# A change to a kernel

A Trainium2 kernel in raw Bass. Each change is traced through the code before it is run; then its result is given, and at the end why.

## The inputs

From the reference program:

~~~python
D_MODEL = 1024
BATCH = 1
SEQ = 256
DEPTH = 1
DEC_BATCH = 1
DEC_SEQ = 64
PAST_LEN = 512
CHUNK = 64
HEAD_DIM = 64
MIX_DIM = D_MODEL
ATT_DIM = MIX_DIM // 2
N_HEADS = ATT_DIM // HEAD_DIM
N_KV_HEADS = max(1, N_HEADS // 4)
Q_PER_KV = N_HEADS // N_KV_HEADS
KV_DIM = N_KV_HEADS * HEAD_DIM
CONV_DIM = MIX_DIM - ATT_DIM
CONV_W = 3
WINDOW = 128
WIN_CHUNKS = WINDOW // CHUNK
IN_DIM = ATT_DIM + 2 * KV_DIM + 3 * CONV_DIM
SPLITS = (ATT_DIM, ATT_DIM + KV_DIM, ATT_DIM + 2 * KV_DIM,
          ATT_DIM + 2 * KV_DIM + CONV_DIM, ATT_DIM + 2 * KV_DIM + 2 * CONV_DIM)
N_EXPERTS = 32
TOP_K = 4
D_FF = D_MODEL
SWIGLU_LIMIT = 7.0
SWIGLU_ALPHA = 1.702
ROW_BLOCK = 128
EPS = 1e-6
NEG = -1e30
kernel_name = 'hybrid_swa_sink_shortconv_moe_stream_step'
_drawn_inputs = setup_inputs
def setup_inputs(seed: int = 0) -> dict:
    key = jax.random.key(seed)
    ks = jax.random.split(key, 19)
    win_cache = min(WINDOW, PAST_LEN)
    def nrm(k, shape, scale=1.0):
        return jax.random.normal(k, shape, jnp.float32) * scale
    return {
        'x_prompt': nrm(ks[0], (BATCH, SEQ, D_MODEL)),
        'x_sample': nrm(ks[1], (DEC_BATCH, DEC_SEQ, D_MODEL)),
        'cache_k': nrm(ks[2], (DEPTH, DEC_BATCH, win_cache, N_KV_HEADS, HEAD_DIM)),
        'cache_v': nrm(ks[3], (DEPTH, DEC_BATCH, win_cache, N_KV_HEADS, HEAD_DIM)),
        'state_conv': nrm(ks[4], (DEPTH, DEC_BATCH, CONV_W - 1, CONV_DIM)),
        'norm1_g': 1.0 + nrm(ks[5], (DEPTH, D_MODEL), 0.1),
        'w_in': nrm(ks[6], (DEPTH, D_MODEL, IN_DIM), D_MODEL ** -0.5),
        'q_norm_g': 1.0 + nrm(ks[7], (DEPTH, HEAD_DIM), 0.1),
        'k_norm_g': 1.0 + nrm(ks[8], (DEPTH, HEAD_DIM), 0.1),
        'sinks': nrm(ks[9], (DEPTH, N_HEADS), 1.0),
        'conv_w': nrm(ks[10], (DEPTH, CONV_W, CONV_DIM), CONV_W ** -0.5),
        'w_out': nrm(ks[11], (DEPTH, MIX_DIM, D_MODEL), MIX_DIM ** -0.5),
        'norm2_g': 1.0 + nrm(ks[12], (DEPTH, D_MODEL), 0.1),
        'w_router': nrm(ks[13], (DEPTH, D_MODEL, N_EXPERTS), D_MODEL ** -0.5),
        'b_router': nrm(ks[14], (DEPTH, N_EXPERTS), 0.01),
        'w_gu': nrm(ks[15], (DEPTH, N_EXPERTS, D_MODEL, 2 * D_FF), D_MODEL ** -0.5),
        'b_gu': nrm(ks[16], (DEPTH, N_EXPERTS, 2 * D_FF), 0.01),
        'w_down': nrm(ks[17], (DEPTH, N_EXPERTS, D_FF, D_MODEL), D_FF ** -0.5),
        'b_down': nrm(ks[18], (DEPTH, N_EXPERTS, D_MODEL), 0.01),
    }
def setup_inputs(seed=0):
    import zlib
    import numpy as np
    out = dict(_drawn_inputs(seed))
    spreads = {}
    factors = {'q_norm_g': 2.719, 'sinks': 8.0, 'b_gu': 8.0, 'b_down': 8.0}
    for name, (base, spread) in spreads.items():
        noise = np.random.default_rng([zlib.crc32(name.encode()), seed]).standard_normal(out[name].shape)
        drawn = base * np.exp(spread * noise) if base else spread * noise
        out[name] = __import__('jax').numpy.asarray(drawn.astype(out[name].dtype))
    for name, factor in factors.items():
        out[name] = (out[name] * factor).astype(out[name].dtype)
    return out
~~~

## The kernel

This version passes the check below. Parts that the changes do not touch are left out, as marked.

~~~python
import itertools
from contextlib import ExitStack
import concourse.bass as bass
from concourse import mybir
ALU = mybir.AluOpType
ACT = mybir.ActivationFunctionType
AX = mybir.AxisListType
F32 = mybir.dt.float32
F32R = mybir.dt.float32r
I32 = mybir.dt.int32
P = 128
CHUNK = 64
HEAD_DIM = 64
# ... lines 14 to 17 left out
CAP = 64
NO_LOGIT = 3.0e38
def hybrid_layer_kernel(nc, x_prompt, x_sample, cache_k, cache_v, state_conv, norm1_g, w_in, q_norm_g,
# ... lines 21 to 23 left out
    SEQ, D = x_prompt.shape[1:]
    DEC = x_sample.shape[1]
# ... lines 26 to 28 left out
    KV = NKV * HEAD_DIM
    ATT = NH * HEAD_DIM
    CONV = conv_w.shape[2]
    CW = conv_w.shape[1]
    WIN = cache_k.shape[2]
    NE = w_router.shape[2]
    FF = w_down.shape[2]
    KT = D // P
    FT = FF // P
    CT = CONV // P
    TOK = SEQ + DEC
    NT = 3
    TT = [(0, P), (P, P), (2 * P, DEC)]
    HALF = D // 2
# ... lines 43 to 47 left out
    PAIRS = NE // 2
    ROUNDS = -(-TOK // CAP)
    FLAT = 2 * FF
    GUC, DNC = KT, FT * D // FLAT
    CH = GUC + DNC
    FPC = FLAT // D
    RING = 17
# ... lines 55 to 58 left out
    with ctx:
# ... lines 60 to 75 left out
        def sem(name):
            return ctx.enter_context(nc.semaphore(name))
        ps = ctx.enter_context(nc.psum_tensor("ps", [P, 8, 512], F32))
# ... lines 79 to 85 left out
        ring = ring_region.put("ring", RING, FLAT)
# ... lines 87 to 98 left out
        b_dn = work_region.put("b_dn", D, rows=NE)
        he = work_region.put("he", FT, 2 * CAP)
        y_hi = work_region.put("y_hi", D, dt=F32R)
        y_lo = work_region.put("y_lo", D, dt=F32R)
        oh = work_region.put("oh", NT, 2, CAP)
        ohg = work_region.put("ohg", NT, 2, CAP)
        ohT = work_region.put("ohT", NT * P, dt=F32R)
# ... lines 106 to 108 left out
        he_last = work_region.put("he_last", FT, 2 * CAP, at=0)
        ohT_last = work_region.put("ohT_last", NT * P, dt=F32R, at=32768)
# ... lines 111 to 127 left out
        ident = sb("ident", [P, P])
        ones = sb("ones", [P, P])
        before = sb("before", [P, P])
# ... lines 131 to 160 left out
        most_i = sb("most_i", [P, 1], I32)
# ... lines 162 to 166 left out
        b_down_in, sink_in, router_in = sem("b_down_in"), sem("sink_in"), sem("router_in")
        vec_in, bias_in, ck_in, cv_in = (sem(n) for n in ("vec_in", "bias_in", "ck_in", "cv_in"))
        chunk_in = [sem(f"chunk_in{q}") for q in range(RING)]
        chunk_used = sem("chunk_used")
        kv_stored = sem("kv_stored")
        y_stored = sem("y_stored")
        zeroed, consts, eps_set, heads_set = sem("zeroed"), sem("consts"), sem("eps_set"), sem("heads_set")
        router_set, conv_pad = sem("router_set"), sem("conv_pad")
        x_sumsq, x_std, x_rstd, x_scaled = (sem(n) for n in ("x_sumsq", "x_std", "x_rstd", "x_scaled"))
        vec_turned, vec_ready = sem("vec_turned"), sem("vec_ready")
        x_turned, xnT_ready = sem("x_turned"), sem("xnT_ready")
        qk_done, qk_squared, head_ss, head_std, head_rstd, qk_ready = (sem(n) for n in (
            "qk_done", "qk_squared", "head_ss", "head_std", "head_rstd", "qk_ready"))
        v_done, v_ready = sem("v_done"), sem("v_ready")
        u_kept, conv_stored, wo_used = sem("u_kept"), sem("conv_stored"), sem("wo_used")
        bch_done, c_copied, u_ready, cv_step, conv_mixed = (sem(n) for n in (
            "bch_done", "c_copied", "u_ready", "cv_step", "conv_mixed"))
        sink_set, scores_done, smx_step, smx_neg, exp_done, probs_ready = (sem(n) for n in (
            "sink_set", "scores_done", "smx_step", "smx_neg", "exp_done", "probs_ready"))
        probs_turned, probsT_ready, att_done, att_mixed = (sem(n) for n in (
            "probs_turned", "probsT_ready", "att_done", "att_mixed"))
        k_turned, k_out_ready = sem("k_turned"), sem("k_out_ready")
        out_done, h_ready, h_sumsq, h_std, h_rstd, hn_ready = (sem(n) for n in (
            "out_done", "h_ready", "h_sumsq", "h_std", "h_rstd", "hn_ready"))
        h_turned, hT_ready, logits_done = sem("h_turned"), sem("hT_ready"), sem("logits_done")
        fold_set, parts_done, parts_copied = sem("fold_set"), sem("parts_done"), sem("parts_copied")
        router_scaled, counted = sem("router_scaled"), sem("counted")
        route, top_ready, gexp_done, sel_ready, ranked, rank_ready = (sem(n) for n in (
            "route", "top_ready", "gexp_done", "sel_ready", "ranked", "rank_ready"))
        counts_ready = sem("counts_ready")
        rows_moved, round_set = sem("rows_moved"), sem("round_set")
        gates_turned, gatesT_ready = sem("gates_turned"), sem("gatesT_ready")
        oh_ready, ohg_step, ohg_ready, oh_turned, gate_ready, ohT_ready = (sem(n) for n in (
# ... lines 200 to 213 stand in the diff
        V_BANK = 2
        SS_BANK = [6, 7]
        BCH_BANK = [3, 4, 5]
        SC = ps[:, 6:8, :].rearrange("p a (b k) -> p (a b) k", b=2)
        PT = ps[:, 0:2, :]
        AO = ps[:, 2, 0:256]
        KO = ps[:, 2, 256:512].rearrange("p (a n) -> p a n", a=2)
        OUT_BANK = [(3, 4), (5, 6)]
        OUT_LAST = [ps[0:DEC, 7, :], ps[DEC:2 * DEC, 2, :]]
        NTH_TILE = (0, 2, 1)
        LG_PARTS = [ps[:, bank, 0:P] for bank in (3, 6, 4)]
# ... lines 225 to 233 left out
        def by_feature(banks):
            return banks.rearrange("p a n -> p (a n)").rearrange("p (a f c) -> p a f c", a=2, c=2 * CAP)
        def gathered_banks(j):
            first = 4 if j < 2 else 2
            return ps[:, first:first + 2, :].rearrange("p a n -> p (a n)").rearrange("p (k c) -> p k c", c=2 * CAP)
        Y = ps[:, 2:4, :]
        OT = ps[:, 1, :]
        GT = ps[0:NE, 7, 0:NT * P]
# ... lines 242 to 248 stand in the diff
        for j in range(PAIRS + 1):
            for pair, chunks in ((j, range(GUC)), (j - 1, range(GUC, CH))):
# ... lines 251 to 263 stand in the diff
        for n, many in LOADS:
            N_LANDED[n % RING] += 1
            for a in range(many):
                LANDED[n + a] = (chunk_in[n % RING], 16 * N_LANDED[n % RING])
        for n in (ALL - 2, ALL - 1):
            N_LANDED[n % RING] += 1
            LANDED[n] = (chunk_in[n % RING], 16 * N_LANDED[n % RING])
        in_dram = w_in.rearrange("l (p k) n -> p (l k) n", p=P)
        def key_window(c):
            if c == SAMPLE:
                return 0, WIN + DEC
            first = max(0, c - WIN // CHUNK)
            return (first % 2) * CHUNK, (c + 1 - first) * CHUNK
        def features(part, f):
            m, a = f // (2 * FPC), f % (2 * FPC)
            first = part * FF + m * 2 * FPC * P + a
            return slice(first, first + 2 * FPC * (P - 1) + 1, 2 * FPC)
# ... lines 281 to 289 stand in the diff
                if at_start:
                    at_start()
                with eng.Fori(1, ROUNDS) as q:
                    if each_round:
                        each_round(q)
                    with eng.Fori(0, NE) as e:
                        have = eng.value_load(counts[0:1, bass.ds(e, 1)], min_val=0, max_val=TOK)
                        with eng.If(have > q * CAP):
                            n = eng.snap(n_reg, min_val=1, max_val=NE * ROUNDS)
                            step(n, e)
# ... lines 300 to 305 stand in the diff
            def load(e, c, many, slot):
                src = gu_dram[e, c // 2] if c < GUC else dn_dram[e, (c - GUC) // 2]
                sp.dma_start(ring[:, slot:slot + many, :].rearrange("p a n -> p (a n)"),
                             src[:, c % 2 * FLAT:(c % 2 + many) * FLAT]).then_inc(chunk_in[slot], 16)
            for t in range(2):
                sp.dma_start(x[:, t, :], x_prompt[0, t * P:(t + 1) * P, :]).then_inc(x_in[t], 16)
            sp.dma_start(x[0:DEC, 2, :], x_sample[0]).then_inc(x_in[2], 16)
            for k in range(0, KT, 2):
                sp.dma_start(w_qkv[:, k:k + 2, :], in_dram[:, k:k + 2, 0:QKV]).then_inc(wqkv_in[k // 2], 16)
            sp.dma_start(ck_nat[:, :], cache_k[0, 0].rearrange("t h d -> t (h d)")).then_inc(ck_in, 16)
            sp.dma_start(cv_nat[:, :], cache_v[0, 0].rearrange("t h d -> t (h d)")).then_inc(cv_in, 16)
            sp.dma_start(sink_row[:, :], sinks.to_broadcast([P, NH])).then_inc(sink_in, 16)
            sp.dma_start(w_chc[:, :, :], in_dram[:, :, QKV + CONV:IN_DIM]).then_inc(wch_in, 16)
            sp.dma_start(w_b[:, :, :], in_dram[:, :, QKV:QKV + CONV]).then_inc(wb_in, 16)
# ... lines 320 to 325 left out
            for first, many in LOADS:
                for n in range(first, first + many):
                    if n == FREE_SLOTS:
                        sp.wait_ge(v_done, 1)
                    if n == QKV_SLOTS:
                        for q in range(2 * FF // (4 * P)):
                            sp.dma_start(b_guT[:, :, 4 * q:4 * q + 4],
                                         b_gu[0].rearrange("e (q p a) -> q p e a", p=P, a=4)[q]).then_inc(bias_in, 16)
                        sp.wait_ge(bch_done, 3 * CT)
                    if BCH_SLOTS <= n < BCH_SLOTS + MIX // 2 - 1:
                        sp.wait_ge(wo_used, n - BCH_SLOTS + 1)
                    if n == BCH_SLOTS + MIX // 2 - 1:
                        sp.wait_ge(out_done, 2 * NT)
                        sp.wait_ge(u_kept, 2)
                if first + many > RING:
# ... lines 341 to 356 stand in the diff
                sp.dma_start(out_rows, x[:, 0:2, :]).then_inc(y_stored, 16)
                sp.dma_start(y_sample[0], x[0:DEC, 2, :]).then_inc(y_stored, 16)
                sp.wait_ge(y_stored, 16 * 6)
            def again(n, e):
                sp.wait_ge(chunk_used, n * CH + ALL - CH)
                for c in range(0, CH, 2):
                    load(e, c, 2, c)
            further_rounds(sp, again, at_end=store_again)
            sp.wait_ge(y_stored, 16 * 4)
            sp.wait_ge(kv_stored, 6 * 16)
            sp.wait_ge(conv_stored, 4 * 16)
        @block.gpsimd
        def _(pool):
            pool.memset(ident[:, :], 0.0).then_inc(zeroed, 1)
            pool.memset(ones[:, :], 1.0).then_inc(zeroed, 1)
            pool.wait_ge(zeroed, 2)
            pool.affine_select(out=ident[:, :], in_=ident[:, :], compare_op=ALU.not_equal, fill=1.0,
                               base=0, pattern=[[-1, P]], channel_multiplier=1).then_inc(consts, 1)
            pool.affine_select(out=before[:, :], in_=ones[:, :], compare_op=ALU.is_gt, fill=0.0,
                               base=0, pattern=[[1, P]], channel_multiplier=-1).then_inc(consts, 1)
            pool.iota(row_ids[:, :], pattern=[[1, CAP]], base=1, channel_multiplier=0,
# ... lines 378 to 384 stand in the diff
            pool.dma_start(rows_of(new_k_sample)[0:roll, :], ck_nat[DEC:WIN, :]).then_inc(kv_stored, 16)
            pool.wait_ge(cv_in, 16)
            pool.dma_start(rows_of(new_v_sample)[0:roll, :], cv_nat[DEC:WIN, :]).then_inc(kv_stored, 16)
            pool.wait_ge(v_ready, 2)
            pool.dma_start(w_rt[:, :, :], w_router.rearrange("l (k p) e -> p (l k) e", p=P)).then_inc(router_in, 16)
            pool.dma_start(g2[:, :].rearrange("p (m a) -> p m a", a=2),
                           norm2_g.rearrange("l (m p a) -> p (l m) a", a=2, p=P)).then_inc(router_in, 16)
            pool.dma_start(b_rt[:, :], b_router.to_broadcast([P, NE])).then_inc(router_in, 16)
            pool.dma_start(rows_of(new_v_prompt), v_nat[:, 1, :]).then_inc(kv_stored, 16)
            pool.dma_start(rows_of(new_v_sample)[roll:WIN, :], v_nat[0:DEC, 2, :]).then_inc(kv_stored, 16)
# ... lines 395 to 402 stand in the diff
            pe.wait_ge(consts, 3)
            for i in range(9):
                mm(ps[:, 7, 0:P], ident[:, :], ident[:, :], start=True, stop=True)
            for t, (_, n) in enumerate(TT):
                pe.wait_ge(x_scaled, t + 1)
                per = KT // len(XT_BANK[t])
                for k in range(KT):
                    out = ps[:, XT_BANK[t][k // per], (k % per) * n:(k % per + 1) * n]
                    last = nc.tensor.transpose(out, hn[0:n, t, k:D:KT], ident[0:n, 0:n])
                last.then_inc(x_turned, 1)
            def turn_vectors():
                pe.wait_ge(xnT_ready, len(TT) + 2)
                pe.wait_ge(vec_in, 16 * 7)
                nc.tensor.transpose(ps[:, B_VEC, 0:NV], vec_rows[:, :], ident[0:NV, 0:NV]).then_inc(vec_turned, 1)
                pe.wait_ge(ck_in, 16)
                nc.tensor.transpose(ps[:, B_VEC, P:2 * P], ck_nat[:, :], ident[:, :]).then_inc(vec_turned, 1)
# ... lines 419 to 426 left out
            for i in range(1 + QT):
                for k in range(KT):
# ... lines 429 to 431 left out
                    cols = w_qkv[:, k, ATT:ATT + KV] if i == 0 else w_qkv[:, k, (i - 1) * P:i * P]
# ... lines 433 to 482 left out
            def attend(c):
# ... lines 484 to 491 left out
                for i, (tile, k0, k1) in enumerate(parts):
                    for jp, g in itertools.product(range(2), range(NKV)):
                        cols = slice(g * HEAD_DIM, (g + 1) * HEAD_DIM)
# ... lines 495 to 555 left out
            def turn_h(t, out, tiles=range(KT)):
                _, n = TT[t]
# ... lines 558 to 560 left out
            def logit_parts(t):
                _, n = TT[t]
# ... lines 563 to 568 left out
            def logits(t):
                _, n = TT[t]
# ... lines 571 to 579 left out
            def ranks_last():
# ... lines 581 to 583 left out
                for t in range(NT):
                    last = mm(COUNTS, ones[:, :], sel[:, t, :], start=(t == 0), stop=(t == NT - 1),
                              skip_group_check=True)
                last.then_inc(counted, 1)
            def gather(j, half, tiles=range(NT), experts=2, some=slice(None)):
                out = gathered_banks(j)
                for k in range(half * KT // 2, (half + 1) * KT // 2)[some]:
                    for t in tiles:
                        last = mm(out[:, k, 0:experts * CAP], hn[:, t, tile_features(k)],
                                  oh[:, t, 0:experts, :].rearrange("p s c -> p (s c)"),
                                  start=(t == 0 and k % (KT // 2) == 0), stop=(t == tiles[-1]), skip_group_check=True)
                return last
# ... lines 596 to 643 left out
            def gate_up(j, k):
                first, second = NTH[(2 * j, k)], NTH[(2 * j + 1, k)]
                for n in (first, second):
                    pe.wait_ge(*LANDED[n])
                for n in range(FLAT // 512):
                    cols = slice(n * 512, (n + 1) * 512)
                    even = mm(gu_banks(j)[0:CAP, n, :], xT[j % 2][:, k, 0:CAP], ring[:, first % RING, cols],
                              start=(k == 0), stop=(k == KT - 1))
                    odd = mm(gu_banks(j)[CAP:P, n, :], xT[j % 2][:, k, CAP:P], ring[:, second % RING, cols],
# ... lines 653 to 655 left out
            def down(j, m, hid=he, out=Y):
                first, second = NTH[(2 * j, GUC + m)], NTH[(2 * j + 1, GUC + m)]
                for n in (first, second):
                    pe.wait_ge(*LANDED[n])
                for a in range(FPC):
                    for half in range(2):
                        f = FPC * m + a
                        cols = slice(a * D + half * HALF, a * D + (half + 1) * HALF)
                        even = mm(out[0:CAP, half, :], hid[:, f, 0:CAP], ring[:, first % RING, cols],
                                  start=(f == 0), stop=(f == FT - 1))
                        odd = mm(out[CAP:P, half, :], hid[:, f, CAP:P], ring[:, second % RING, cols],
                                 start=(f == 0), stop=(f == FT - 1))
                even.then_inc(chunk_used, 1)
                odd.then_inc(chunk_used, 1)
            def turn_gu(told, banks):
                for part, copied in enumerate((g_copied, u_copied)):
                    pe.wait_ge(copied, told)
# ... lines 673 to 676 left out
            def turn_oh(told):
                pe.wait_ge(ohg_ready, told)
                for t in range(NT):
                    last = nc.tensor.transpose(OT[:, t * P:(t + 1) * P], ohg[:, t, :, :].rearrange("p s c -> p (s c)"),
                                               ident[:, :])
                last.then_inc(oh_turned, 1)
            def scatter(j, u):
                t, half = u // 2, u % 2
                cols = slice(half * HALF, (half + 1) * HALF)
                for y in (y_hi, y_lo):
                    last = mm(ps[:, half, :], ohT[:, t * P:(t + 1) * P], y[:, cols],
                              start=(y is y_hi), stop=(y is y_lo and j != BIASED), skip_group_check=True)
                if j == BIASED:
# ... lines 690 to 702 stand in the diff
                    pe.wait_ge(gatesT_ready, 1)
                if j >= 2:
                    pe.wait_ge(u_biased, j)
# ... lines 706 to 722 stand in the diff
                        if k == 1:
                            pe.wait_ge(ohT_ready, j - 1)
# ... lines 725 to 736 stand in the diff
                                pe.wait_ge(u_biased, 1)
                        gather(j + 1, (k - 3) // 2).then_inc(gathered, 1)
                if j == 0:
                    continue
                pe.wait_ge(he_ready, j)
                if j + 1 < PAIRS:
                    pe.wait_ge(xT_front, j + 2)
                    pe.wait_ge(xT_back, j + 2)
# ... lines 745 to 752 stand in the diff
                        if j == 1:
                            pe.wait_ge(u_biased, 1)
                        else:
# ... lines 756 to 786 stand in the diff
                down(L, m, he_last, Y_LAST)
                if m == 0:
                    pe.wait_ge(ohT_ready, L)
                    turn_oh(PAIRS)
                else:
# ... lines 792 to 810 stand in the diff
                for half in range(2):
                    gather(PAIRS, half, experts=1).then_inc(gathered, 1)
                turn_oh(n + PAIRS)
                pe.wait_ge(xT_front, n + PAIRS)
                pe.wait_ge(xT_back, n + PAIRS)
                GU = gu_banks(PAIRS)
                for k in range(GUC):
                    pe.wait_ge(chunk_in[k // 2 * 2], n * 16 + 16 * N_LANDED[k // 2 * 2])
                    for c in range(FLAT // 512):
                        last = mm(GU[0:CAP, c, :], xT[0][:, k, 0:CAP], ring[:, k, c * 512:(c + 1) * 512],
                                  start=(k == 0), stop=(k == KT - 1))
                    last.then_inc(chunk_used, 1)
                turn_gu(n + PAIRS, GU)
                pe.wait_ge(he_ready, n + PAIRS)
                for m in range(DNC):
                    pe.wait_ge(chunk_in[GUC + m // 2 * 2], n * 16 + 16 * N_LANDED[GUC + m // 2 * 2])
                    for a in range(FPC):
                        for half in range(2):
                            f = FPC * m + a
                            last = mm(Y[0:CAP, half, :], he[:, f, 0:CAP],
                                      ring[:, GUC + m, a * D + half * HALF:a * D + (half + 1) * HALF],
                                      start=(f == 0), stop=(f == FT - 1))
                    last.then_inc(chunk_used, 1)
                pe.wait_ge(ohT_ready, n + PAIRS)
                pe.wait_ge(yl_ready, n + PAIRS)
                for u in range(2 * NT):
                    t, half = u // 2, u % 2
                    if u >= 2:
                        pe.wait_ge(added, n * 2 * NT + ADDED_LATE + u - 1)
                    for y in (y_hi, y_lo):
# ... lines 841 to 847 stand in the diff
            rows = vec_rows
            act.dma_start(g1[:, :], norm1_g.rearrange("l (p k) -> (l p) k", p=P)).then_inc(g1_in, 16)
            act.wait_ge(eps_set, 1)
            A(smx[:, 0, 0:1], eps[:, :], ACT.Sqrt).then_inc(warm, 1)
            act.dma_start(rows[V_CONV:V_CONV + CW * CT, :],
                           conv_w.rearrange("l w (c p) -> (l w c) p", p=P)).then_inc(vec_in, 16)
            for g in range(2):
                half = slice(g * HEAD_DIM, (g + 1) * HEAD_DIM)
                act.dma_start(rows[V_QG:V_QG + 1, half], q_norm_g).then_inc(vec_in, 16)
                act.dma_start(rows[V_KG:V_KG + 1, half], k_norm_g).then_inc(vec_in, 16)
            act.dma_start(rows[V_STATE:V_G2, :],
                           state_conv.rearrange("l b r (c p) -> (l b r c) p", p=P)).then_inc(vec_in, 16)
            act.dma_start(rows[V_G2:NV, :], norm2_g.rearrange("l (k p) -> (l k) p", p=P)).then_inc(vec_in, 16)
# ... lines 861 to 869 left out
            A(hn[0:DEC, 2, :], x[0:DEC, 2, :], ACT.Copy, scale=st[0:DEC, 2, 2:3]).then_inc(x_scaled, 1)
            def square_head(i):
                act.wait_ge(qk_done, i + 1)
                A(qk_sq[:, i, :], ps[:, QK_BANK[i], 0:TOK], ACT.Square).then_inc(qk_squared, 1)
# ... lines 874 to 925 left out
            def square_h(t):
                _, n = TT[t]
# ... lines 928 to 932 left out
            def root_h(t):
                _, n = TT[t]
# ... lines 935 to 937 left out
            def scale_h(t):
                _, n = TT[t]
                act.wait_ge(h_rstd, NTH_TILE.index(t) + 1)
                A(hn[0:n, t, :], x[0:n, t, :], ACT.Copy, scale=st[0:n, 2, t:t + 1]).then_inc(hn_ready, 1)
            def copy_parts(t):
                _, n = TT[t]
# ... lines 944 to 961 left out
            nc.scalar.copy(hT[:, 0:KT // 2, :], TURNED_HALF[0]).then_inc(hT_ready, 1)
# ... lines 963 to 970 left out
            def copy_g(banks):
                nc.scalar.copy(gu_sb[:, 0:FF], banks[:, 0:2, :].rearrange("p a n -> p (a n)")).then_inc(g_copied, 1)
            def sigmoid(told, j):
                act.wait_ge(g_ready, told)
                A(xT[j % 2][:, :, :], ge[:, :, :], ACT.Sigmoid, scale=ALPHA).then_inc(sig_ready, 1)
            def scale_y(told, rows):
                act.wait_ge(gate_ready, told)
# ... lines 978 to 980 left out
            for j in range(PAIRS):
                if j == 0:
                    act.wait_ge(gates_turned, 1)
                    nc.scalar.copy(gatesT[:, :], GT).then_inc(gatesT_ready, 1)
                if j >= 1:
                    sigmoid(j, j - 1)
                if j >= 2:
                    act.wait_ge(chunk_used, used_up_to(2 * j - 3, CH - 1))
                    act.wait_ge(scattered, 2 * NT * (j - 2))
                    scale_y(j - 1, Y)
                act.wait_ge(chunk_used, used_up_to(2 * j + 1, GUC - 1))
# ... lines 992 to 1017 stand in the diff
                copy_g(gu_banks(PAIRS))
                sigmoid(n + PAIRS, PAIRS)
                act.wait_ge(chunk_used, n * CH + ALL)
                scale_y(n + PAIRS, Y)
            further_rounds(act, again)
        @block.vector
        def _(dve):
# ... lines 1025 to 1032 left out
            for q in range(P // NE):
                part = slice(q * NE, (q + 1) * NE)
                V.tensor_copy(fold[part, :], ident[part, part]).then_inc(fold_set, 1)
            V.memset(gates[DEC:P, NT - 1, :], 0.0).then_inc(router_set, 1)
            V.memset(sel[DEC:P, NT - 1, :], 0.0).then_inc(router_set, 1)
            V.memset(uT[:, :, 0:CW - 1], 0.0).then_inc(conv_pad, 1)
            def scale_x(t):
                _, n = TT[t]
# ... lines 1041 to 1153 left out
            def add_h(t, half):
                _, n = TT[t]
                cols = slice(half * HALF, (half + 1) * HALF)
# ... lines 1157 to 1159 left out
            def invert_h(t):
                _, n = TT[t]
# ... lines 1162 to 1168 left out
            def choose(t):
                _, n = TT[t]
# ... lines 1171 to 1242 left out
            def move_xT(j, tiles):
                n = len(range(KT)[tiles])
                return V.tensor_tensor(xT[j % 2][:, tiles, :], gathered_banks(j)[:, tiles, :],
                                       g2[:, tiles].unsqueeze(2).to_broadcast([P, n, 2 * CAP]), ALU.mult)
            def copy_xT(told, j, half):
                dve.wait_ge(gathered, 2 * told - 1 + half)
                move_xT(j, slice(half * KT // 2, (half + 1) * KT // 2)).then_inc((xT_front, xT_back)[half], 1)
            def copy_u(banks):
                V.tensor_copy(gu_sb[:, FF:FLAT], banks[:, 2:4, :].rearrange("p a n -> p (a n)")).then_inc(u_copied, 1)
            def gate_and_up(told, banks, e, experts=2):
# ... lines 1253 to 1259 left out
                dve.wait_ge(gu_turned, 2 * told - 1)
                biased(0, ge).then_inc(g_biased, 1)
                dve.wait_ge(g_biased, told)
                V.tensor_scalar(ge[:, :, :], ge[:, :, :], LIMIT, None, ALU.min).then_inc(g_ready, 1)
                dve.wait_ge(gu_turned, 2 * told)
                biased(1, ue).then_inc(u_biased, 1)
                dve.wait_ge(u_biased, told)
                V.tensor_scalar(ue[:, :, :], ue[:, :, :], LIMIT, -LIMIT, ALU.min, ALU.max).then_inc(u_clipped, 1)
            def hidden(told, j, to=he):
                sg = xT[j % 2]
                dve.wait_ge(sig_ready, told)
                V.tensor_tensor(sg[:, :, :], ge[:, :, :], sg[:, :, :], ALU.mult).then_inc(gs_ready, 1)
                dve.wait_ge(u_clipped, told)
                dve.wait_ge(gs_ready, told)
                V.scalar_tensor_tensor(out=to[:, :, :], in0=ue[:, :, :], scalar=1.0, in1=sg[:, :, :],
                                       op0=ALU.add, op1=ALU.mult).then_inc(he_ready, 1)
            def split_yl(told, rows):
                dve.wait_ge(yh_ready, told)
                V.scalar_tensor_tensor(out=y_lo[:, :], in0=rows.rearrange("p a n -> p (a n)"),
                                       scalar=gate_row[:, 0:1], in1=y_hi[:, :],
                                       op0=ALU.mult, op1=ALU.subtract).then_inc(yl_ready, 1)
            def add_rows(base, u, bank):
                t, half = u // 2, u % 2
                _, m = TT[t]
                cols = slice(half * HALF, (half + 1) * HALF)
                dve.wait_ge(scattered, base + u + 1)
                V.tensor_tensor(x[0:m, t, cols], ps[0:m, bank, :], x[0:m, t, cols], ALU.add).then_inc(added, 1)
            dve.wait_ge(kv_stored, 6 * 16)
            dve.wait_ge(first_gathered, 1)
# ... lines 1289 to 1295 stand in the diff
                    mark(2 * j + 2).then_inc(oh_ready, 1)
                if j == 0:
                    finish_routing()
                if j == 1:
                    dve.wait_ge(bias_in, 4 * 16)
                    gate_and_up(1, gu_banks(0), 0)
                if j >= 1:
                    if j >= 2:
                        dve.wait_ge(chunk_used, used_up_to(2 * j - 3, CH - 1))
                    hidden(j, j - 1)
                if j >= 2:
                    dve.wait_ge(gate_ready, j - 1)
                    dve.wait_ge(scattered, 2 * NT * (j - 2))
# ... lines 1309 to 1320 left out
                dve.wait_ge(chunk_used, used_up_to(2 * j + 1, GUC - 1))
# ... lines 1322 to 1324 left out
                if j >= 1:
                    gate_and_up(j + 1, gu_banks(j), 2 * j)
                    dve.wait_ge(scattered, 2 * NT * (j - 1))
# ... lines 1328 to 1330 left out
                    split_ohT(j, ohT)
            dve.wait_ge(oh_turned, PAIRS - 1)
            mark_gates(PAIRS, NE - 2)
            hidden(PAIRS, PAIRS - 1, he_last)
            dve.wait_ge(gate_ready, PAIRS - 1)
            dve.wait_ge(scattered, 2 * NT * (PAIRS - 2))
# ... lines 1337 to 1354 stand in the diff
                V.memset(smx[:, 0, 2:3], 0.0)
            def again(n, e):
                dve.wait_ge(added, n * 2 * NT + ADDED_LATE)
                dve.wait_ge(oh_turned, n + PAIRS - 1)
                mark(e, 1).then_inc(oh_ready, 1)
                mark_gates(n + PAIRS, e, 1)
                for half in range(2):
                    copy_xT(n + PAIRS, PAIRS, half)
                split_ohT(n + PAIRS, ohT)
                dve.wait_ge(chunk_used, n * CH + ALL - DNC)
# ... lines 1365 to 1371 left out
            further_rounds(dve, again, next_round, at_start=lambda: dve.wait_ge(y_stored, 16 * 4),
                           at_end=lambda: V.memset(smx[:, 0, 1:2], 0.0).then_inc(y_ready, 1))
# ... lines 1374 to 1394 left out
~~~

## The check

Each version is built for the chip and then run in the instruction-level simulator with its race detector on. The run must end, and the outputs must be finite and agree with the reference within bounds. A version can fail by a data race, a semaphore race, a deadlock, NaN or inf, wrong values, a read of memory that it has not written, or a refusal by the build. The simulator fills memory that was never written with NaN and refuses most reads of bytes that still belong to an earlier tile. The race detector takes semaphore waits and drains, with what follows from them, as order. Queue order serves between TensorE's matmuls and transposes, except in the row-tile case below; on another engine it does not order a compute instruction's write after an earlier compute instruction's read, whatever the distance. It also counts as data races, when nothing orders them, two engines on one PSUM bank and 32-partition quadrant, reads included; two matmuls from different row tiles of one tiling mode into one bank and quadrant; and two Pool instructions in which different Q7 cores both read or both write the same 16 partitions, the cores being counted from each operand's start partition. A wait on an engine's compute instruction covers its earlier compute instructions. Most reads of SBUF or PSUM bytes last written under another tensor's name are refused, padding included.

## Change 1, to the kernel above

~~~diff
--- before.py
+++ after.py
@@ -200,14 +200,16 @@
             "oh_ready", "ohg_step", "ohg_ready", "oh_turned", "gate_ready", "ohT_ready"))
         gathered, xT_front, xT_back = sem("gathered"), sem("xT_front"), sem("xT_back")
         first_gathered, xT_first = sem("first_gathered"), sem("xT_first")
-        hn_padded, x_padded = sem("hn_padded"), sem("x_padded")
-        last_in, front_down, front_yh, front_yl, front_added = (sem(n) for n in (
-            "last_in", "front_down", "front_yh", "front_yl", "front_added"))
+        hn_padded = sem("hn_padded")
+        last_in, front_down, front_yh, front_yl = (sem(n) for n in ("last_in", "front_down", "front_yh", "front_yl"))
         g_copied, u_copied, gu_turned = sem("g_copied"), sem("u_copied"), sem("gu_turned")
         g_biased, g_ready, u_biased, u_clipped, sig_ready, gs_ready, he_ready = (sem(n) for n in (
             "g_biased", "g_ready", "u_biased", "u_clipped", "sig_ready", "gs_ready", "he_ready"))
         yh_ready, yl_ready = sem("yh_ready"), sem("yl_ready")
         scattered, last_but_one, added, y_ready = (sem(n) for n in ("scattered", "last_but_one", "added", "y_ready"))
+        rows_joined = sem("rows_joined")
+        left_out = [sem(f"left_out{t}") for t in range(NT)]
+        right_out = [sem(f"right_out{t}") for t in range(NT)]
         B_VEC = 2
         XT_BANK = [(0, 1), (2, 3), (4,)]
         QK_BANK = [5, 3, 4, 0, 1]
@@ -242,7 +244,7 @@
         Y_LAST = ps[:, 4:6, :]
         LAST_BANK = [0, 2, 6, 3, 7, 1]
         BIASED = 6
-        ADDED_LATE = 2 * NT * (PAIRS - 2) - 4
+        ADDED_LATE = 2 * NT * (PAIRS - 2) - 2 * NT
         gu_dram = w_gu.rearrange("l e (m p a) f -> (l e) m p (a f)", a=2, p=P)
         dn_dram = w_down.rearrange("l e (m p a) n -> (l e) m p (a n)", a=2 * FPC, p=P)
         IN_USE, ORDER = [], []
@@ -251,13 +253,14 @@
                 if 0 <= pair < PAIRS:
                     IN_USE += [(2 * pair + s, c) for c in chunks for s in range(2)]
                     ORDER += [(2 * pair + s, c + a) for c in chunks[::2] for s in range(2) for a in range(2)]
-        ALL, FINE = len(ORDER), 4 * GUC + 4
+        ALL, EARLY, FINE = len(ORDER), 3 * GUC, 4 * GUC + 4
+        ORDER[:EARLY] = IN_USE[:EARLY]
         ORDER[ALL - FINE:] = IN_USE[ALL - FINE:]
         NTH = {ec: n for n, ec in enumerate(ORDER)}
         def used_up_to(e, c):
             return IN_USE.index((e, c)) + 1
-        LOADS = []
-        for n in range(0, ALL - FINE, 2):
+        LOADS = [(n, 1) for n in range(EARLY)]
+        for n in range(EARLY, ALL - FINE, 2):
             LOADS += [(n, 2)] if n % RING < RING - 1 else [(n, 1), (n + 1, 1)]
         LOADS += [(n, 1) for n in range(ALL - FINE, ALL - 2)]
         LANDED, N_LANDED = {}, [0] * RING
@@ -281,9 +284,12 @@
         def tile_features(k):
             first = k // 2 * 2 * P + k % 2
             return slice(first, first + 2 * P - 1, 2)
-        def further_rounds(eng, step, each_round=None, at_start=None, at_end=None):
+        def most_rows(eng):
             eng.wait_ge(counts_ready, 2)
-            top = eng.value_load(most_i[0:1, 0:1], min_val=0, max_val=TOK)
+            return eng.value_load(most_i[0:1, 0:1], min_val=0, max_val=TOK)
+        def further_rounds(eng, step, each_round=None, at_start=None, at_end=None, top=None):
+            if top is None:
+                top = most_rows(eng)
             with eng.If(top > CAP):
                 n_reg = eng.alloc_register("n_block_" + str(eng.engine).split(".")[-1])
                 eng.reg_mov(n_reg, 1)
@@ -300,6 +306,7 @@
                             eng.reg_add(n_reg, n_reg, 1)
                 if at_end:
                     at_end()
+        out_rows = y_prompt[0].rearrange("(t p) d -> p t d", p=P)
         block = ctx.enter_context(nc.Block())
         @block.sync
         def _(sp):
@@ -341,16 +348,19 @@
                     sp.wait_ge(chunk_used, max(used_up_to(*ORDER[n - RING]) for n in range(max(RING, first), first + many)))
                 load(*ORDER[first], many, first % RING)
             sp.wait_ge(chunk_used, max(used_up_to(*ORDER[n - RING]) for n in (ALL - 2, ALL - 1)))
-            for a in range(FPC):
+            for half in range(2):
+                cols = slice(half * HALF, (half + 1) * HALF)
                 for n in (ALL - 2, ALL - 1):
                     e, c = ORDER[n]
-                    first = (c - GUC) % 2 * FLAT + a * D
-                    sp.dma_start(ring[:, n % RING, a * D:(a + 1) * D], dn_dram[e, (c - GUC) // 2][:, first:first + D]
-                                 ).then_inc((chunk_in[n % RING], last_in)[a], 16)
-            out_rows = y_prompt[0].rearrange("(t p) d -> p t d", p=P)
-            for t in range(2):
-                sp.wait_ge(added, 2 * NT * (PAIRS - 2) + t + 1)
-                sp.dma_start(out_rows[:, t, HALF:D], x[:, t, HALF:D]).then_inc(y_stored, 16)
+                    first = (c - GUC) % 2 * FLAT
+                    rows = dn_dram[e, (c - GUC) // 2][:, first:first + FLAT].rearrange("p (a n) -> p a n", n=D)
+                    sp.dma_start(ring[:, n % RING, :].rearrange("p (a n) -> p a n", n=D)[:, :, cols], rows[:, :, cols]
+                                 ).then_inc((chunk_in[n % RING], last_in)[half], 16)
+            sp.wait_ge(right_out[0], 1)
+            sp.dma_start(out_rows[:, 0, HALF:D], x[:, 0, HALF:D]).then_inc(y_stored, 16)
+            sp.wait_ge(right_out[2], 1)
+            sp.wait_ge(left_out[2], 1)
+            sp.dma_start(y_sample[0], x[0:DEC, 2, :]).then_inc(y_stored, 16)
             def store_again():
                 sp.wait_ge(y_ready, 1)
                 sp.wait_ge(y_stored, 16 * 4)
@@ -378,7 +388,6 @@
                       allow_small_or_imprecise_dtypes=True).then_inc(consts, 1)
             pool.wait_ge(consts, 3)
             pool.memset(hn[DEC:P, NT - 1, :], 0.0).then_inc(hn_padded, 1)
-            pool.memset(x[DEC:P, NT - 1, :], 0.0).then_inc(x_padded, 1)
             roll = WIN - DEC
             rows_of = lambda a: a[0, 0].rearrange("t h d -> t (h d)")
             pool.wait_ge(ck_in, 16)
@@ -395,8 +404,6 @@
             pool.wait_ge(k_out_ready, 2)
             pool.dma_start(rows_of(new_k_prompt), k_out[:, 0, :]).then_inc(kv_stored, 16)
             pool.dma_start(rows_of(new_k_sample)[roll:WIN, :], k_out[0:DEC, 1, :]).then_inc(kv_stored, 16)
-            pool.wait_ge(counts_ready, 2)
-            pool.dma_start(b_dn[:, :], b_down[0]).then_inc(b_down_in, 16)
         @block.tensor
         def _(pe):
             mm = nc.tensor.matmul
@@ -690,13 +697,6 @@
                     last = mm(ps[:, half, :], gatesT[:, t * P:(t + 1) * P], b_dn[:, cols], start=False, stop=True,
                               skip_group_check=True)
                 last.then_inc(scattered, 1)
-            def keep_left():
-                pe.wait_ge(added, 2 * NT * (PAIRS - 2))
-                pe.wait_ge(u_biased, PAIRS)
-                pe.wait_ge(x_padded, 1)
-                for t in range(NT):
-                    mm(ps[:, LAST_BANK[2 * t], :], ident[:, :], x[:, t, 0:HALF], start=True, stop=False,
-                       skip_group_check=True)
             for j in range(PAIRS):
                 pe.wait_ge(*((xT_front, j + 1) if j else (xT_first, 1)))
                 if j == 1:
@@ -706,17 +706,30 @@
                 for k in range(GUC):
                     if j == 0 and k == 2:
                         pe.wait_ge(xT_front, 1)
-                    if k == (KT // 2 if j == 0 else 0):
+                    if j == 0 and k == 4:
+                        pe.wait_ge(xT_first, 2)
+                    if k == (5 if j == 0 else 0):
                         pe.wait_ge(xT_back, j + 1)
                     gate_up(j, k)
                     if j == 0:
                         if k == 0:
                             gather(0, 0, (1,), some=slice(2, 4)).then_inc(gathered, 1)
                         if k == 1:
-                            gather(0, 1, (0, 2), some=slice(2, 4))
-                            gather(0, 1, (1,)).then_inc(gathered, 1)
+                            gather(0, 1, (1,), some=slice(0, 2)).then_inc(first_gathered, 1)
+                        if k == 2:
+                            pe.wait_ge(xT_first, 2)
+                            gather(0, 1, some=slice(2, 4)).then_inc(gathered, 1)
+                        if k == 3:
+                            pe.wait_ge(oh_ready, 2)
+                            gather(1, 0, some=slice(0, 2))
                         if k == 4:
+                            gather(1, 0, some=slice(2, 3))
                             turn_gates()
+                        if k == 5:
+                            gather(1, 0, some=slice(3, 4)).then_inc(gathered, 1)
+                            gather(1, 1, some=slice(0, 1))
+                        if k == 6:
+                            gather(1, 1, some=slice(1, 4)).then_inc(gathered, 1)
                     if j == 1 and k == 1:
                         turn_gu(1, gu_banks(0))
                     if k in (1, 3, 5) and j >= 2:
@@ -725,12 +738,12 @@
                             pe.wait_ge(yl_ready, j - 1)
                             if j - 2 == BIASED:
                                 pe.wait_ge(gatesT_ready, 1)
-                                pe.wait_ge(b_down_in, 16)
+                                pe.wait_ge(b_down_in, 16 * (NE // 8))
                         else:
                             pe.wait_ge(added, 2 * NT * (j - 2) + k - 1)
                         scatter(j - 2, k - 1)
                         scatter(j - 2, k)
-                    if k in (3, 5) and j + 1 < PAIRS:
+                    if k in (3, 5) and 1 <= j < PAIRS - 1:
                         if k == 3:
                             pe.wait_ge(oh_ready, j + 2)
                             if j == 1:
@@ -745,8 +758,6 @@
                 else:
                     pe.wait_ge(yl_ready, j - 1)
                 for m in range(DNC):
-                    if j == PAIRS - 1 and m == DNC - 1:
-                        keep_left()
                     down(j - 1, m)
                     if m == 0:
                         turn_gu(j + 1, gu_banks(j))
@@ -756,31 +767,29 @@
                             pe.wait_ge(added, 2 * NT * (j - 1))
                         turn_oh(j)
             L = PAIRS - 1
-            def scatter_last(y, to, half, start, stop):
+            def scatter_last(y, to, half, start, told=None):
                 for t in range(NT):
                     last = mm(ps[:, LAST_BANK[2 * t + half], :], to[:, t * P:(t + 1) * P],
-                              y[:, half * HALF:(half + 1) * HALF], start=start and t < 2, stop=stop,
+                              y[:, half * HALF:(half + 1) * HALF], start=start, stop=told is scattered,
                               skip_group_check=True)
-                    if stop:
-                        last.then_inc(scattered, 1)
-                return last
-            def down_last():
+                    if told:
+                        last.then_inc(told, 1)
+            def down_last(half):
                 first, second = ALL - 2, ALL - 1
-                for n in (first, second):
-                    pe.wait_ge(*LANDED[n])
+                if half == 0:
+                    for n in (first, second):
+                        pe.wait_ge(*LANDED[n])
+                else:
+                    pe.wait_ge(last_in, 32)
                 for a in range(FPC):
-                    if a == FPC - 1:
-                        pe.wait_ge(last_in, 32)
-                    for half in range(2):
-                        f = FT - FPC + a
-                        cols = slice(a * D + half * HALF, a * D + (half + 1) * HALF)
-                        even = mm(Y_LAST[0:CAP, half, :], he_last[:, f, 0:CAP], ring[:, first % RING, cols],
-                                  start=False, stop=(f == FT - 1))
-                        odd = mm(Y_LAST[CAP:P, half, :], he_last[:, f, CAP:P], ring[:, second % RING, cols],
-                                 start=False, stop=(f == FT - 1))
-                        if a == FPC - 1:
-                            even.then_inc((front_down, chunk_used)[half], 1)
-                            odd.then_inc((front_down, chunk_used)[half], 1)
+                    f = FT - FPC + a
+                    cols = slice(a * D + half * HALF, a * D + (half + 1) * HALF)
+                    even = mm(Y_LAST[0:CAP, half, :], he_last[:, f, 0:CAP], ring[:, first % RING, cols],
+                              start=False, stop=(f == FT - 1))
+                    odd = mm(Y_LAST[CAP:P, half, :], he_last[:, f, CAP:P], ring[:, second % RING, cols],
+                             start=False, stop=(f == FT - 1))
+                even.then_inc((front_down, chunk_used)[half], 1)
+                odd.then_inc((front_down, chunk_used)[half], 1)
             pe.wait_ge(he_ready, PAIRS)
             pe.wait_ge(u_biased, PAIRS)
             for m in range(DNC - 1):
@@ -792,19 +801,18 @@
                     if m == 1:
                         pe.wait_ge(yl_ready, L)
                         pe.wait_ge(ohT_ready, PAIRS)
-                    if m == 2:
-                        mm(ps[:, LAST_BANK[5], :], ident[:, :], x[:, 2, HALF:D], start=True, stop=False,
-                           skip_group_check=True)
-                    scatter_last(y_hi, ohT, m - 1, m == 2, False)
-                    last = scatter_last(y_lo, ohT, m - 1, False, False)
-            last.then_inc(last_but_one, 1)
-            down_last()
+                        pe.wait_ge(added, 2 * NT * (PAIRS - 2))
+                    scatter_last(y_hi, ohT, m - 1, True)
+                    scatter_last(y_lo, ohT, m - 1, False, last_but_one)
+            top = most_rows(pe)
+            down_last(0)
+            down_last(1)
             for half in range(2):
                 pe.wait_ge((front_yh, yh_ready)[half], (1, PAIRS)[half])
-                scatter_last(y_hi, ohT_last, half, False, False)
+                pe.wait_ge(rows_joined, NT * (half + 1))
+                scatter_last(y_hi, ohT_last, half, False)
                 pe.wait_ge((front_yl, yl_ready)[half], (1, PAIRS)[half])
-                scatter_last(y_lo, ohT_last, half, False, True)
-            pe.wait_ge(front_added, NT + 1)
+                scatter_last(y_lo, ohT_last, half, False, scattered)
             def again(n, e):
                 pe.wait_ge(added, n * 2 * NT + ADDED_LATE)
                 pe.wait_ge(oh_ready, n + PAIRS)
@@ -841,7 +849,11 @@
                         last = mm(ps[:, half, :], ohT[0:CAP, t * P:(t + 1) * P],
                                   y[0:CAP, half * HALF:(half + 1) * HALF], start=(y is y_hi), stop=(y is y_lo))
                     last.then_inc(scattered, 1)
-            further_rounds(pe, again)
+            def results_out():
+                for t in range(NT):
+                    pe.wait_ge(left_out[t], 1)
+                    pe.wait_ge(right_out[t], 1)
+            further_rounds(pe, again, at_start=results_out, top=top)
         @block.scalar
         def _(act):
             A = nc.scalar.activation
@@ -992,26 +1004,33 @@
                 if j >= 1:
                     act.wait_ge(he_ready, j)
                 copy_g(gu_banks(j))
+                if j == 3:
+                    for q in range(NE // 8):
+                        act.dma_start(b_dn[8 * q:8 * q + 8, :], b_down[0, 8 * q:8 * q + 8, :]).then_inc(b_down_in, 16)
             sigmoid(PAIRS, PAIRS - 1)
             act.wait_ge(chunk_used, used_up_to(NE - 3, CH - 1))
             act.wait_ge(scattered, 2 * NT * (PAIRS - 2))
             scale_y(PAIRS - 1, Y)
             act.wait_ge(gate_ready, PAIRS)
-            act.wait_ge(last_but_one, 1)
+            act.wait_ge(last_but_one, 2 * NT)
             act.wait_ge(front_down, 2)
             A(y_hi[:, 0:HALF], Y_LAST[:, 0, :], ACT.Copy, scale=gate_row[:, 0:1]).then_inc(front_yh, 1)
             act.wait_ge(chunk_used, ALL)
             A(y_hi[:, HALF:D], Y_LAST[:, 1, :], ACT.Copy, scale=gate_row[:, 0:1]).then_inc(yh_ready, 1)
-            for t, (_, n) in enumerate(TT):
-                act.wait_ge(scattered, 2 * NT * (PAIRS - 2) + t + 1)
-                nc.scalar.copy(x[0:n, t, 0:HALF], ps[0:n, LAST_BANK[2 * t], :]).then_inc(front_added, 1)
-            act.wait_ge(front_added, 2)
-            act.dma_start(y_prompt[0].rearrange("(t p) d -> p t d", p=P)[:, :, 0:HALF], x[:, 0:2, 0:HALF]
-                          ).then_inc(y_stored, 16)
-            act.wait_ge(scattered, 2 * NT * (PAIRS - 1))
-            nc.scalar.copy(x[0:DEC, 2, HALF:D], ps[0:DEC, LAST_BANK[5], :]).then_inc(front_added, 1)
-            act.wait_ge(front_added, 4)
-            act.dma_start(y_sample[0], x[0:DEC, 2, :]).then_inc(y_stored, 16)
+            def copy_out(u, told):
+                half, t = u // NT, u % NT
+                _, n = TT[t]
+                cols = slice(half * HALF, (half + 1) * HALF)
+                act.wait_ge(scattered, 2 * NT * (PAIRS - 2) + u + 1)
+                nc.scalar.copy(x[0:n, t, cols], ps[0:n, LAST_BANK[2 * t + half], :]).then_inc(told, 1)
+            copy_out(0, left_out[0])
+            copy_out(1, left_out[1])
+            copy_out(NT + 1, right_out[1])
+            act.wait_ge(left_out[0], 1)
+            act.wait_ge(left_out[1], 1)
+            act.dma_start(out_rows[:, :, 0:HALF], x[:, 0:2, 0:HALF]).then_inc(y_stored, 16)
+            act.wait_ge(right_out[1], 1)
+            act.dma_start(out_rows[:, 1, HALF:D], x[:, 1, HALF:D]).then_inc(y_stored, 16)
             def again(n, e):
                 act.wait_ge(scattered, n * 2 * NT + 2 * NT * (PAIRS - 2))
                 act.wait_ge(chunk_used, n * CH + ALL - DNC)
@@ -1289,7 +1308,10 @@
             move_xT(0, slice(0, 2)).then_inc(xT_first, 1)
             dve.wait_ge(gathered, 1)
             move_xT(0, slice(2, 4)).then_inc(xT_front, 1)
-            copy_xT(1, 0, 1)
+            dve.wait_ge(first_gathered, 2)
+            move_xT(0, slice(4, 6)).then_inc(xT_first, 1)
+            dve.wait_ge(gathered, 2)
+            move_xT(0, slice(6, 8)).then_inc(xT_back, 1)
             for j in range(PAIRS):
                 if j + 1 < PAIRS:
                     dve.wait_ge(gathered, 2 * (j + 1))
@@ -1337,18 +1359,28 @@
             split_yl(PAIRS - 1, Y)
             dve.wait_ge(yl_ready, PAIRS - 1)
             split_ohT(PAIRS, ohT_last)
+            for u in range(2 * NT):
+                half, t = u // NT, u % NT
+                _, n = TT[t]
+                bank = ps[0:n, LAST_BANK[2 * t + half], :]
+                dve.wait_ge(last_but_one, u + 1)
+                V.tensor_tensor(bank, bank, x[0:n, t, half * HALF:(half + 1) * HALF], ALU.add).then_inc(rows_joined, 1)
             dve.wait_ge(gate_ready, PAIRS)
-            dve.wait_ge(last_but_one, 1)
             for half in range(2):
                 dve.wait_ge((front_yh, yh_ready)[half], (1, PAIRS)[half])
                 cols = slice(half * HALF, (half + 1) * HALF)
                 V.scalar_tensor_tensor(out=y_lo[:, cols], in0=Y_LAST[:, half, :], scalar=gate_row[:, 0:1],
                                        in1=y_hi[:, cols], op0=ALU.mult, op1=ALU.subtract
                                        ).then_inc((front_yl, yl_ready)[half], 1)
-            for t, (_, n) in enumerate(TT[:2]):
-                dve.wait_ge(scattered, 2 * NT * (PAIRS - 2) + NT + t + 1)
-                V.tensor_tensor(x[0:n, t, HALF:D], ps[0:n, LAST_BANK[2 * t + 1], :], x[0:n, t, HALF:D], ALU.add
-                                ).then_inc(added, 1)
+            def copy_out(u, told):
+                half, t = u // NT, u % NT
+                _, n = TT[t]
+                cols = slice(half * HALF, (half + 1) * HALF)
+                dve.wait_ge(scattered, 2 * NT * (PAIRS - 2) + u + 1)
+                V.tensor_copy(x[0:n, t, cols], ps[0:n, LAST_BANK[2 * t + half], :]).then_inc(told, 1)
+            copy_out(2, left_out[2])
+            copy_out(NT, right_out[0])
+            copy_out(NT + 2, right_out[2])
             def next_round(q):
                 V.tensor_scalar(row_ids[:, :], row_ids[:, :], float(CAP), None, ALU.add).then_inc(round_set, 1)
                 dve.wait_ge(round_set, q)
~~~

### Trace

1. Hunks, in order.
   - Semaphores: `x_padded` and `front_added` go. `rows_joined`, `left_out[3]` and `right_out[3]` arrive, a net of five.
   - `ADDED_LATE` goes from 80 to 78.
   - `ORDER[:24]` becomes `IN_USE[:24]`, and the first 24 loads are single.
   - `most_rows` is split out of `further_rounds`; `out_rows` moves up.
   - SP: the last two chunks load by column half, and three waits and two stores replace the old ones.
   - Pool: the `x` padding memset and the `b_dn` DMA go.
   - PE: `keep_left` goes, and the pair 0 and 1 gathers (banks 4, 5) are respread. `scatter_last` and `down_last` are rewritten over banks 0,2,6,3,7,1 and 4,5. `results_out` is added.
   - ACT: four `b_dn` DMAs at j == 3, and new output copies.
   - DVE: pair 0 is moved in four pieces, six in-place PSUM adds are added, and there are new output copies.

2. Ring order. KT=8, GUC=8, DNC=4, CH=12, PAIRS=16, ALL=384, FINE=36. `IN_USE[:24]` is 16 chunks of pair 0 and c=0..3 of experts 2 and 3. The old `ORDER[16:24]` holds (2,0),(2,1),(3,0),(3,1),(2,2),(2,3),(3,2),(3,3), the same set. So ORDER stays a permutation. `ORDER[24:26]` is (2,4),(2,5), so the first double load starts on an even c. At n=17 the wait is `used_up_to(*ORDER[0])`, which is 1; at n=24 it covers ORDER[7] and ORDER[8]. LANDED and N_LANDED follow LOADS, and the further rounds use N_LANDED. Nothing is off.

3. Does a single load wait for less on first use of slots 0 to 16? Each `if n == ...` wait is keyed to its own n and stands before the load. A double load had also taken the wait of n+1. The exact overlap of slots with the older tensors is in left-out lines. The printed waits are written per slot, and no printed line contradicts them.

4. Last chunks. ORDER[382]=(30,11) and ORDER[383]=(31,11), slots 8 and 9. `first` is 3 % 2 * 2048 = 2048, and the DRAM row has 4*1024 columns, so the slice ends at 4096. Half 0 increments `chunk_in`, half 1 `last_in` to 32. `down_last(0)` waits LANDED and reads columns a*D+0..511 for a=0,1; `down_last(1)` waits `last_in, 32`. Reads match loads. `front_down` reaches 2 after both left accumulations, `chunk_used` reaches 384 after the right ones.

5. Pair 0 gathers. The half-1 tiles sit in bank 5. The old code at k=1 gathered (0,2) only for tiles 6,7 and then t=1 for all, so tiles 4,5 of (0,2) were gathered earlier, with the start at tile 4.
   - k=1 now finishes tiles 4,5 and sets `first_gathered` to 2; DVE then reads bank 5.
   - Does PE write bank 5 during that read? At k=2 `pe.wait_ge(xT_first, 2)` precedes `gather(0, 1, some=slice(2, 4))`, which closes it.
   - Tiles 6,7 have no start matmul. Their bits were cleared by tile 4's start, so t=0 overwrites and t=1,2 add.
   - gate_up reads tiles 4,5 after `xT_first` 2, and tiles 6,7 after `xT_back` 1, waited at k=5.

6. Pair 1 gathers use banks 4,5 too. Bank 4 is written at k=3, after `xT_front` 1 was waited at k=2 and `xT_first` 2. Bank 5 is first written at k=5, after `xT_back` 1. `oh_ready` 2 comes from `mark(2)`, which stands behind `gathered` 2, set at k=2. `gathered` 3 and 4 come at k=5 and 6, and all four tiles of each half are covered (0:2, 2:3, 3:4; then 0:1, 1:4).
   Does `turn_gates` at k=4 now wait for something behind `gathered` 3? DVE's printed order is mark, then `finish_routing()`, with the copies later. The body is left out; no printed cycle exists.

7. Removed `keep_left` carried waits for `added` 84 and `u_biased` 16. `turn_oh(15)` writes bank 1, and `pe.wait_ge(added, 2 * NT * (j - 1))` gives 84 there. `u_biased` PAIRS is waited again before `down(L, ...)`. At m=1 `added` 84, `yl_ready` L and `ohT_ready` PAIRS are waited. These cover banks 0 and 1, the Y reads in 2 and 3, the OT read in bank 1, and the turned values in 6 and 7.

8. In-place joins. For u=0..5, half=u//3 and t=u%3 give banks 0,6,7,2,3,1. PE's y_lo scatters increment `last_but_one` in that same order. DVE touches bank 0 at 1 while PE goes on to 6, and no later PE write to these banks precedes `rows_joined` 3 or 6. Each add has one PSUM input, one SBUF input and fp32 output, which is legal.
   Does the following `start=False` matmul keep the joined value? The Trainium skill's PSUM page says VectorE writes leave the has_written bits alone and a matmul accumulates onto engine data where the bit is set. The y_hi scatter had `start=True` and set those columns, so it adds.
   Is DVE's read of x ordered after its earlier adds? PE waited `added` 84 before `last_but_one`, so it is. Rows 64..127 of tile 2 get no addend and are never copied out, so the removed padding is not missed.

9. y_hi and y_lo overwrites. ACT waits `last_but_one` 6. DVE waited 6 in the last join. PE's reads for pair 14 are over. ACT reads bank 4 after `front_down` 2 while PE writes bank 5. DVE reads bank 4 after `front_yh`.

10. Output copies. `scattered` goes from 84 to 90 in the order u=0..5. ACT takes u=0,1,4 (banks 0,6,3), DVE u=2,3,5 (banks 7,2,1). Every piece is copied once, and each bank has had its y_lo write. The x overwrite follows the join read through `rows_joined`, PE and `scattered`. Stores: ACT left of tiles 0,1 and right of tile 1; SP right of tile 0 and the sample, behind both of its semaphores. Four stores give `y_stored` 64, which SP awaits.

11. Further rounds. At n=1, n*6+78 is 84, the true count of `added`; u=2 waits 85, the first add of that round. DVE starts behind `y_stored` 64, PE behind all six copy semaphores. `scattered` 90 matches ACT's wait. `most_rows(pe)` waits `counts_ready` itself, and the returned value is passed as `top`.

12. `b_dn`. ACT issues four DMAs at j=3 behind `he_ready` 3; DVE's `finish_routing` precedes its first `hidden`. Rows 0..31 are all covered. The reader at j=8 waits 16*4=64. Older users of those bytes are in left-out lines, but the issue point lies well past routing.

13. Weighing. No fault appears in the printed lines. The residual risks are first-use slot overlap under single loads, and the older contents of `b_dn`. The riskiest new access is DVE's in-place add into banks that PE accumulates into afterwards, closed by `pe.wait_ge(rows_joined, NT * (half + 1))` and by the has_written rule. The forecast is a pass.

Verdict before the run: it passes the check (chance of passing: 83 in 100).

### Result

The version passed the check. It also gave the right result on a Trainium2 chip.

## Why change 1 passed

A near version failed with a data race:

~~~text
PsumBankConflict: PSUM bank conflict (core 0): DVE READ(ps) and the earlier PE WRITE(ps) both use PSUM bank 5, partitions 0-31, and nothing orders them: the earlier instruction is PE instruction #441 and engine DVE is only synchronized with PE instructions through #431.
Prior Instruction I-1230 :  PE Matmult out=[dt.float32@ps_set+2816:[[4096, 128], [1, 128]]] in=[dt.float32@oh_63_set+128:[[384, 128], [1, 128]], dt.float32@hn_set+1792:[[3072, 128], [2, 128]]] start_tensor_calc=False stop_tensor_calc=False tile_size=(128, 128) tile_position=(0, 0) 
[cut]
~~~

From that version to this one:

~~~diff
--- before.py
+++ after.py
@@ -709,5 +709,5 @@
                     if j == 0 and k == 4:
                         pe.wait_ge(xT_first, 2)
-                    if k == (6, 4, 0)[min(j, 2)]:
+                    if k == (5 if j == 0 else 0):
                         pe.wait_ge(xT_back, j + 1)
                     gate_up(j, k)
@@ -718,4 +718,5 @@
                             gather(0, 1, (1,), some=slice(0, 2)).then_inc(first_gathered, 1)
                         if k == 2:
+                            pe.wait_ge(xT_first, 2)
                             gather(0, 1, some=slice(2, 4)).then_inc(gathered, 1)
                         if k == 3:
@@ -727,8 +728,7 @@
                         if k == 5:
                             gather(1, 0, some=slice(3, 4)).then_inc(gathered, 1)
+                            gather(1, 1, some=slice(0, 1))
                         if k == 6:
-                            gather(1, 1, some=slice(0, 2))
-                        if k == 7:
-                            gather(1, 1, some=slice(2, 4)).then_inc(gathered, 1)
+                            gather(1, 1, some=slice(1, 4)).then_inc(gathered, 1)
                     if j == 1 and k == 1:
                         turn_gu(1, gu_banks(0))
~~~

The most fragile place is bank 5 in pair 0. DVE now takes tiles 4 and 5 as soon as `dve.wait_ge(first_gathered, 2)` passes, while tiles 6 and 7 of the same bank still lack their matmuls. What keeps it right is `pe.wait_ge(xT_first, 2)` at `k == 2`, before `gather(0, 1, some=slice(2, 4))`. DVE's `move_xT(0, slice(4, 6)).then_inc(xT_first, 1)` supplies that count.

The near version lacks that wait. Its prior instruction I-1230 writes `ps_set+2816`, and 2816 = 5*512 + 256: bank 5, tile 6. Offset 128 in `oh` is t=1, and 1792 = 1024 + 768 in `hn` is t=1, tile 6. That is the t=1 matmul of this gather. The DVE read is likely the move of tiles 4 and 5. DVE is synchronized only through #431, before #441, which fits a wait on `first_gathered`.

The columns differ, but the rule goes by bank and 32-partition quadrant. The message applies it, and the Trainium skill's PSUM page says such an overlap raises an error and can return wrong data on the chip. The kernel before the change moved this half in one `copy_xT(1, 0, 1)`, behind `gathered` 2.

The late in-place adds hold too: `start=True` had set the bits, and `rows_joined` orders the next matmuls.

The trace in hindsight. The forecast was right. Step 5 decided it: it asked whether PE writes bank 5 during DVE's read and closed that with `pe.wait_ge(xT_first, 2)`, the line the near version lacks.

Its 84, 90, 78 and 64, the slots 8 and 9, and the bank order 0, 6, 7, 2, 3, 1 all come out again.

Steps 3, 6 and 12 left something to unprinted lines: slot overlap on first use, the body of `finish_routing()`, and the older users of `b_dn`. Step 5's placing of tile 4's start also rests on an earlier gather that is not printed. The pass settles these for the simulator, and the chip gave the right result.

To carry over. When a change lets one engine read part of a PSUM bank before the rest is gathered, check that the next matmul into any column of that bank and quadrant waits for that read to finish.
